# A change to a kernel

A Trainium2 kernel in Tile. Each change is traced through the code before it is run; then its result is given, and at the end why.

## The inputs

From the reference program:

~~~python
D_MODEL = 1024
BATCH = 1
SEQ = 512
DEPTH = 2
N_A_LAYERS = DEPTH // 2
N_B_LAYERS = DEPTH - N_A_LAYERS
CHUNK = 128
GMLP_WIDTH = 2 * D_MODEL
GMLP_GROUPS = 16
GMLP_GROUP_DIM = GMLP_WIDTH // GMLP_GROUPS
N_HEADS = 16
HEAD_DIM = D_MODEL // N_HEADS
Q_BLOCK = 128
FFN_HIDDEN = -(-8 * D_MODEL // (3 * 256)) * 256
EPS = 1e-6
kernel_name = "yoco_gmlp_fox_adaln_sandwich"
_drawn_inputs = setup_inputs
def setup_inputs(seed: int = 0) -> dict:
    key = jax.random.key(seed)
    ks = jax.random.split(key, 26)
    D, F, GW = D_MODEL, FFN_HIDDEN, GMLP_WIDTH
    def nrm(k, shape, scale):
        return jax.random.normal(k, shape, jnp.float32) * scale
    def gain(k, shape):
        return 1.0 + nrm(k, shape, 0.05)
    return {
        "x": nrm(ks[0], (BATCH, SEQ, D), 1.0),
        "c": nrm(ks[1], (BATCH, D), 1.0),
        "ada_w": nrm(ks[2], (DEPTH, D, 6 * D), 0.5 * D ** -0.5),
        "ada_b": nrm(ks[3], (DEPTH, 6 * D), 0.01),
        "pre_mix_g": gain(ks[4], (DEPTH, D)),
        "post_mix_g": gain(ks[5], (DEPTH, D)),
        "pre_ffn_g": gain(ks[6], (DEPTH, D)),
        "post_ffn_g": gain(ks[7], (DEPTH, D)),
        "ffn_w_gu": nrm(ks[8], (DEPTH, D, 2 * F), D ** -0.5),
        "ffn_w_down": nrm(ks[9], (DEPTH, F, D), F ** -0.5),
        "a_w_in": nrm(ks[10], (N_A_LAYERS, D, 2 * GW), D ** -0.5),
        "a_b_in": nrm(ks[11], (N_A_LAYERS, 2 * GW), 0.01),
        "a_ln_g": gain(ks[12], (N_A_LAYERS, GW)),
        "a_ln_b": nrm(ks[13], (N_A_LAYERS, GW), 0.01),
        "a_w_s": nrm(ks[14], (N_A_LAYERS, GMLP_GROUPS, CHUNK, CHUNK), 0.5 * CHUNK ** -0.5),
        "a_b_s": 1.0 + nrm(ks[15], (N_A_LAYERS, GMLP_GROUPS, CHUNK), 0.1),
        "a_w_out": nrm(ks[16], (N_A_LAYERS, GW, D), GW ** -0.5),
        "kv_ada_w": nrm(ks[17], (D, 2 * D), 0.5 * D ** -0.5),
        "kv_ada_b": nrm(ks[18], (2 * D,), 0.01),
        "kv_norm_g": gain(ks[19], (D,)),
        "kv_w": nrm(ks[20], (D, 2 * D + N_HEADS), D ** -0.5),
        "kv_b_f": jax.random.uniform(ks[21], (N_HEADS,), jnp.float32, 1.0, 5.0),
        "k_norm_g": gain(ks[22], (HEAD_DIM,)),
        "b_w_qg": nrm(ks[23], (N_B_LAYERS, D, 2 * D), D ** -0.5),
        "b_q_norm_g": gain(ks[24], (N_B_LAYERS, HEAD_DIM)),
        "b_w_o": nrm(ks[25], (N_B_LAYERS, D, D), D ** -0.5),
    }
def setup_inputs(seed=0):
    import zlib
    import numpy as np
    out = dict(_drawn_inputs(seed))
    spreads = {}
    factors = {'pre_mix_g': 2.991,
     'post_ffn_g': 2.765,
     'a_b_in': 8.0,
     'a_ln_g': 8.0,
     'a_ln_b': 55.33,
     'kv_ada_b': 8.0,
     'kv_norm_g': 4.006,
     'k_norm_g': 8.0,
     'b_q_norm_g': 6.878}
    for name, (base, spread) in spreads.items():
        noise = np.random.default_rng([zlib.crc32(name.encode()), seed]).standard_normal(out[name].shape)
        drawn = base * np.exp(spread * noise) if base else spread * noise
        out[name] = __import__('jax').numpy.asarray(drawn.astype(out[name].dtype))
    for name, factor in factors.items():
        out[name] = (out[name] * factor).astype(out[name].dtype)
    return out
~~~

## The kernel

This version passes the check below. Parts that the changes do not touch are left out, as marked.

~~~python
from collections import deque
from contextlib import ExitStack
import concourse.bass as bass
import concourse.tile as tile
from concourse import mybir
from concourse.masks import make_identity
from concourse._compat import with_exitstack
F32 = mybir.dt.float32
F32R = mybir.dt.float32r
I32 = mybir.dt.int32
BF16 = mybir.dt.bfloat16
AF = mybir.ActivationFunctionType
ALU = mybir.AluOpType
AX = mybir.AxisListType
PSUM = bass.MemoryType.PSUM
P = 128
D = 1024
S = 512
NT = S // P
KT = D // P
GW = 2048
NG = 16
FF = 2816
NF = FF // P
NH = 16
HD = 64
EPS = 1e-6
BIG = 1.0e30
RSQ_MAGIC = float(0x5F3759DF)
C_ADAB = 0
C_KVB = 96
C_PREM = 112
C_POSTM = 128
C_PREF = 144
C_POSTF = 160
C_KVG = 176
C_BS = 184
NCOL = 200
VF_W = (352, 344, 344)
VF_O = (0, 352, 696)
ORDER = (
    "f f B f f f g t1 C f t0 f f V t2 t3 s0 f s1 f f f v0 v1 H s2 s3 v2 z0 v3 f f",
    "f z1 f R L t1 t3 g f f t0 f t2 f T s0 s1 f f f f v0 s2 s3 v1 v2 v3",
)
TRANS_BANK = "aapp"
def f32(ap):
    return ap.bitcast(F32)
@with_exitstack
def tile_yoco_trunk(ctx: ExitStack, tc: tile.TileContext, x, c, cols, ada_t, kv_ada_t,
                    w_in0, w_in, b_in, ln_g, ln_b, ws_t, w_out, w_gu, w_down,
                    w_k, w_vf, w_q, w_gate, w_o, kqn, bf, out):
    nc = tc.nc
    sub, add, mul = ALU.subtract, ALU.add, ALU.mult
    TT, TS, STT = nc.vector.tensor_tensor, nc.vector.tensor_scalar, nc.vector.scalar_tensor_tensor
    ACT, MM = nc.scalar.activation, nc.tensor.matmul
    const = ctx.enter_context(tc.tile_pool(name="const", bufs=1))
    small = ctx.enter_context(tc.tile_pool(name="small", bufs=2))
    hp = ctx.enter_context(tc.tile_pool(name="hp", bufs=16))
    wp = ctx.enter_context(tc.tile_pool(name="wp", bufs=2))
    acc = ctx.enter_context(tc.tile_pool(name="acc", bufs=4, space=PSUM))
    aux = ctx.enter_context(tc.tile_pool(name="aux", bufs=2, space=PSUM))
    dram = ctx.enter_context(tc.tile_pool(name="dram", bufs=2, space=bass.MemoryType.DRAM))
    c_bc = const.tile([P, D], F32, name="c_bc")
    c_row = small.tile([1, D], F32, name="c_row", tag="t4", bufs=2)
    nc.sync.dma_start(c_row, c)
    colv = const.tile([P, NCOL], F32, name="colv")
    nc.sync.dma_start(colv, cols)
    xs = []
    def load_x(pool, **kw):
        for n in range(NT):
            xs.append(pool.tile([P, D], F32, name=f"x{n}", **kw))
            nc.sync.dma_start(xs[n], x[n * P:(n + 1) * P, :])
    ident = const.tile([P, P], F32, name="ident")
    make_identity(nc, ident)
    identr = const.tile([P, P], F32R, name="identr")
    nc.vector.tensor_copy(identr, ident)
    ones = const.tile([P, P], F32, name="ones")
    nc.vector.memset(ones, 1.0)
    ACT(c_row, c_row, AF.Silu)
    c_ps = [aux.tile([P, 512], F32, name="ps_s") for j in range(2)]
    for j in range(2):
        MM(c_ps[j], ones[0:1, :], c_row[:, j * 512:(j + 1) * 512], start=True, stop=True)
    def raw_tile():
        return wp.tile([P, 1024], F32, name="raw", tag="raw", bufs=3)
    def load_split(src, width=1024, lo_eng=nc.vector, pool=None, bufs=2, slot=1024, hi_eng=None,
                   tag=None):
        raw = raw_tile()
        nc.sync.dma_start(raw[:, :width], src)
        pool = pool or wp
        hi = pool.tile([P, slot], F32R, name="whi", tag=tag or "whi", bufs=bufs)
        if hi_eng is None:
            ACT(hi[:, :width], raw[:, :width], AF.Copy)
        else:
            hi_eng.tensor_copy(hi[:, :width], raw[:, :width])
        lo = pool.tile([P, slot], F32R, name="wlo", tag=tag or "wlo", bufs=bufs)
        lo_eng.tensor_tensor(lo[:, :width], raw[:, :width], f32(hi[:, :width]), sub)
        return hi, lo
    def cols_of(hl_, nw):
        return lambda j: tuple(t[:, j * nw:(j + 1) * nw] for t in hl_)
    def load_split_h(src):
        raw = raw_tile()
        nc.sync.dma_start(raw, src)
        parts = []
        for j in range(2):
            hi = hp.tile([P, S], F32R, name="hT")
            ACT(hi, raw[:, j * 512:(j + 1) * 512], AF.Copy)
            lo = hp.tile([P, S], F32R, name="hT")
            TT(lo, raw[:, j * 512:(j + 1) * 512], f32(hi), sub)
            parts.append((hi, lo))
        return lambda j: parts[j]
    def rsqrt(dst, s0, s1, width):
        m, t, q = (small.tile([P, 32], F32, name=f"rs_{i}", bufs=3)[:, :width] for i in range(3))
        if s1 is None:
            TS(m, s0, EPS, None, add)
        else:
            STT(m, s0, EPS, s1, add, add)
        TS(dst.bitcast(I32), m.bitcast(I32), -0.5, RSQ_MAGIC, mul, add)
        TT(t, dst, dst, mul)
        TT(t, t, m, mul)
        TS(q, t, 0.375, -1.25, mul, add)
        TT(q, q, t, mul)
        STT(dst, q, 1.875, dst, add, mul)
        TT(t, dst, dst, mul)
        STT(t, t, -0.5, m, mul, mul)
        STT(dst, t, 1.5, dst, add, mul)
    def rsqrt1(dst, s0, s1, width=1, keep=lambda ins: ins, between=lambda: None):
        m, t = (small.tile([P, 2], F32, name=f"rq_{i}", bufs=3)[:, :width] for i in range(2))
        if s1 is None:
            keep(TS(m, s0, EPS, None, add))
        else:
            STT(m, s0, EPS, s1, add, add)
        keep(ACT(t, m, AF.Sqrt))
        between()
        keep(nc.vector.reciprocal(dst, t))
        keep(TT(t, dst, dst, mul))
        keep(STT(t, t, -0.5, m, mul, mul))
        keep(STT(dst, t, 1.5, dst, add, mul))
    bg = deque()
    def run_bg(k=1):
        for _ in range(k):
            if bg:
                bg.popleft()()
    bgp = []
    def ada_block(src, dst):
        raw = bgp[-1].tile([P, 1024], F32, name="rawb", bufs=1) if bgp else raw_tile()
        nc.sync.dma_start(raw, src)
        nc.vector.tensor_tensor_reduce(raw, raw, c_bc, 1.0, 0.0, mul, add, dst)
    def ada_src(which, blk):
        kind, layer, j = which
        return kv_ada_t[j, blk] if kind == "kv" else ada_t[layer, j, blk]
    def ada_bias(which):
        kind, layer, j = which
        o = C_KVB + 8 * j if kind == "kv" else C_ADAB + 48 * layer + 8 * j
        return colv[:, o:o + 8]
    def pair_cols(name, w_scale, w_shift, c_gain):
        a = const.tile([P, KT], F32, name=f"A_{name}")
        b = const.tile([P, KT], F32, name=f"B_{name}")
        for blk in range(KT):
            bg.append(lambda blk=blk: ada_block(ada_src(w_scale, blk), a[:, blk:blk + 1]))
        for blk in range(KT):
            bg.append(lambda blk=blk: ada_block(ada_src(w_shift, blk), b[:, blk:blk + 1]))
        def fin():
            TT(a, a, ada_bias(w_scale), add)
            STT(a, a, 1.0, colv[:, c_gain:c_gain + 8], add, mul)
            TT(b, b, ada_bias(w_shift), add)
        bg.append(fin)
        return a, b
    def gate_row(name, w_gate_, c_gain, defer=False):
        g = const.tile([P, KT], F32, name=f"g_{name}")
        box = []
        for blk in range(KT):
            bg.append(lambda blk=blk: ada_block(ada_src(w_gate_, blk), g[:, blk:blk + 1]))
        def fin():
            TT(g, g, ada_bias(w_gate_), add)
            TT(g, g, colv[:, c_gain:c_gain + 8], mul)
            row = const.tile([P, D], F32, name="grow", tag="grow", bufs=1)
            box.append(row)
            d = dram.tile([1, D], F32, name="gd")
            nc.sync.dma_start(d.rearrange("o (p k) -> (o p) k", k=KT), g)
            nc.sync.dma_start(row, d.partition_broadcast(P))
        if defer:
            return box, fin
        bg.append(fin)
        return box
    edge = {}
    def behind_norm():
        es = ExitStack()
        for e in "AD":
            es.enter_context(tc.issue_after(edge[e].ins))
        return es
    def new_h():
        hh = [hp.tile([P, S], F32R, name="hT") for _ in range(2 * KT)]
        return hh[:KT], hh[KT:]
    def evac_h(h, kt, cs, src, a, b, full_eng, hi_eng, lo_eng, full=None):
        hi, lo = h[0][kt][:, cs], h[1][kt][:, cs]
        w = cs.stop - cs.start
        if full is None:
            full = small.tile([P, w], F32, name="hfull", tag="t2" if w == S else "hf", bufs=3 if w == S else 4)
        if full_eng is nc.scalar:
            edge["A"] = ACT(full, src, AF.Identity, bias=b[:, kt:kt + 1], scale=a[:, kt:kt + 1])
        else:
            edge["D"] = TS(full, src, a[:, kt:kt + 1], b[:, kt:kt + 1], mul, add)
        if hi_eng is nc.scalar:
            ACT(hi, full, AF.Copy)
        else:
            nc.vector.tensor_copy(hi, full)
        last = lo_eng.tensor_tensor(lo, full, f32(hi), sub)
        if lo_eng is nc.vector:
            edge["D"] = last
    def x_scaled(n, r):
        xr = small.tile([P, D], F32, name="xr", tag="t4", bufs=2)
        ACT(xr, xs[n], AF.Copy, scale=r[:, n:n + 1])
        return xr
    def prenorm_half(half, r, h, a, b, keep=None):
        xr = [x_scaled(2 * half + j, r) for j in range(2)]
        cs = slice(half * 256, half * 256 + 256)
        for kp in range(KT // 2):
            ps = aux.tile([P, 2, 256], F32, name="ps_x", tag="ps_s" if kp % 2 else "ps_t")
            for i in range(2):
                kt = 2 * kp + i
                for j in range(2):
                    nc.tensor.transpose(ps[:, i, j * P:(j + 1) * P], xr[j][:, kt * P:(kt + 1) * P], ident)
            for i in range(2):
                evac_h(h, 2 * kp + i, cs, ps[:, i, :], a, b, (nc.scalar, nc.vector)[kp % 2], nc.vector,
                       nc.vector if kp % 2 and i else nc.gpsimd)
            if keep is not None:
                nc.scalar.copy(keep[kp][:, :, cs], ps)
    def moving(srcs, kts, nw, lhs, evac, width=1024, tail=0, tail_load=None, groups=None,
               extra=None, n_bg=1):
        banks = {}
        npc = len(srcs)
        per = kts // npc
        def mms(i, n, piece):
            if n not in banks:
                banks[n] = acc.tile([P, 512], F32, name="acc")[:, :nw]
            for j in range(per):
                kt = i * per + j
                lh, ll = lhs(kt, n)
                wh, wl = piece(j)
                MM(banks[n], lh, wh, start=kt == 0, stop=False)
                MM(banks[n], lh, wl, start=False, stop=False)
                MM(banks[n], ll, wh, start=False, stop=kt == kts - 1)
        for i in range(npc - tail):
            piece = cols_of(load_split(srcs[i], width), nw)
            if extra:
                extra(i)
            run_bg(n_bg)
            for n in range(NT):
                mms(i, n, piece)
                if i == npc - 1:
                    evac(n, banks[n])
        if tail:
            held = []
            for i in range(npc - tail, npc):
                held.append((i, tail_load(i - (npc - tail), srcs[i])))
            for grp in groups or [[n] for n in range(NT)]:
                for i, piece in held:
                    for n in grp:
                        mms(i, n, piece)
                        if i == npc - 1:
                            evac(n, banks[n])
    def sumsq(src, dst):
        junk = small.tile([P, 512], BF16, name="junk", tag="junk", bufs=1)
        ACT(junk[:, :src.shape[-1]], src, AF.Square, scale=D ** -0.5, accum_out=dst)
    def first_half(y0, ss, row):
        def evac(n, ps):
            TT(y0[:, n, :], ps, row()[:, 0:512], mul)
            sumsq(ps, ss[:, 2 * n:2 * n + 1])
        return evac
    def residual(n, y0, ps, ss, row, sx, raw=1):
        sumsq(ps, ss[:, 2 * n + 1:2 * n + 2])
        y1 = small.tile([P, 512], F32, name="y1", bufs=1)
        r = small.tile([P, 1], F32, name="rpost")
        def gain():
            TT(y1, ps, row[:, raw * 512:raw * 512 + 512], mul)
# ... lines 276 to 285 left out
    def xrs(n, sx, r):
        rsqrt1(r[:, n:n + 1], sx[:, 2 * n:2 * n + 1], sx[:, 2 * n + 1:2 * n + 2])
    def hl(h):
        return lambda kt, n: (h[0][kt][:, n * P:(n + 1) * P], h[1][kt][:, n * P:(n + 1) * P])
    def down(src, td, qa, qb, fp, fd, row, done):
        H = 256
        NP = NF // 2
        TAIL = 4
        ss = fd.tile([P, 2 * NT], F32, name="ss")
        Z, X = ([acc.tile([P, 512], F32, name="acc") for _ in range(2)] for _ in range(2))
        Y, W = ([aux.tile([P, 512], F32, name="ps_x", tag=t) for _ in range(2)] for t in ("ps_t", "ps_s"))
        def held_tile(name, dt=F32):
            return fp.tile([P, 2, 512], dt, name=name, tag="qa", bufs=NP)
        def halves(*srcs):
            r = raw_tile()
            for z, sr in enumerate(srcs):
                nc.sync.dma_start(r[:, z * 512:z * 512 + 512], sr)
            return [r[:, z * 512:z * 512 + 512] for z in range(len(srcs))]
        def parts(w, held=False):
            if not held:
                hi, lo = (hp.tile([P, S], F32R, name="hT") for _ in range(2))
            else:
                q = held_tile("wq", F32R)
                hi, lo = q[:, 0], q[:, 1]
            ACT(hi, w, AF.Copy)
            TT(lo, w, f32(hi), sub)
            return hi, lo
        def parts_q(*qs, held=False):
            if held:
                q = fp.tile([P, 2, 512], F32R, name="qh", tag="qb", bufs=NP)
                hi, lo = q[:, 0], q[:, 1]
            else:
                hi, lo = (wp.tile([P, 1024], F32R, name=t, tag=t, bufs=2) for t in ("whi", "wlo"))
# ... lines 319 to 326 left out
        def prod(bank, a, w, start, stop):
            (ah, al), (wh, wl) = a, w
            MM(bank, ah, wh, start=start, stop=False, skip_group_check=True)
            MM(bank, ah, wl, start=False, stop=False, skip_group_check=True)
            MM(bank, al, wh, start=False, stop=stop, skip_group_check=True)
        def b21(i):
            return src[0, i, :, 512:]
        def b22(i):
            return src[1, i, :, 512:]
# ... lines 336 to 355 left out
        V = [aux.tile([P, 512], F32, name="ps_x", tag="ps_t") for _ in range(2)]
# ... lines 357 to 367 left out
        def second(t):
            n = 2 + t
            TT(uw[t], V[t].unsqueeze(1).broadcast_to([P, 2, 512]), uw[t], add)
            sumsq(uw[t][:, 1], ss[:, 2 * n:2 * n + 1])
            TT(uw[t][:, 1], uw[t][:, 1], g[:, 512:], mul)
            done(n, uw[t][:, 0], uw[t][:, 1], ss, g)
# ... lines 374 to 379 left out
        held = []
# ... lines 381 to 400 left out
    def weight_sums(src, i, td):
# ... lines 402 to 404 left out
        t13 = [small.tile([P, S], F32, name="t13", tag="t2", bufs=3) for _ in range(2)]
        t24 = small.tile([P, 2, S], F32, name="t24", tag="t4", bufs=2)
# ... lines 407 to 413 left out
    def ffn(layer, h, row, done, fast=False):
        H = 256
        with tc.tile_pool(name=f"ffn{layer}", bufs=1) as fp:
            if fast:
                qa, qb = [], []
                td = [dram.tile([P, 4, 512], F32, name=f"td{i}", bufs=1) for i in range(NF // 2)]
            FIRST = 3
            late, n_late = ("qb", NF // 2) if fast else ("hid", NF)
            hid = [[], []]
            def new_hid(m):
                if fast and m % 2 == 0:
                    for q, tag in ((qa, "qa"), (qb, "qb")):
                        q.append(fp.tile([P, 4, H], F32, name=tag, tag=tag, bufs=NF // 2))
                elif not fast:
                    t = fp.tile([P, 2, S], F32R, name="hid", bufs=NF)
                    for q in range(2):
                        hid[q].append(t[:, q])
            with tc.tile_pool(name=f"fw{layer}", bufs=2) as fw:
                bgp.append(fw)
                def prods(bank, w, cs, off):
                    hi, lo = w
                    o = bank[:, off:off + cs.stop - cs.start]
                    todo = [(kt, z) for kt in range(KT) for z in range(3)]
                    if cs.stop - cs.start < S:
                        todo.sort(key=lambda q: q[1] == 2)
                    for i, (kt, z) in enumerate(todo):
                        ks = slice(kt * P, kt * P + P)
                        MM(o, (hi, hi, lo)[z][:, ks], h[z == 1][kt][:, cs], start=i == 0, stop=i == 3 * KT - 1)
                def act(m, g, u, cs):
                    if cs.start == 0:
                        new_hid(m)
                    sg = fw.tile([P, S], F32, name="sg")[:, cs]
# ... lines 446 to 455 left out
                def sums(i):
                    a22, s1, s2, a11 = (qa[i][:, z] for z in range(4))
                    a21, s3, s4, a12 = (qb[i][:, z] for z in range(4))
                    for o, x0, x1, op in ((s1, a21, a22, add), (s2, s1, a11, sub), (s3, a11, a21, sub), (s4, a12, s2, sub)):
                        nc.gpsimd.tensor_tensor(o, x0, x1, op)
                ws = [[load_split(w_gu[layer, m, j], pool=(wp, fw, fp)[m], tag=(None, None, late)[m],
                                  bufs=(2, 2, n_late)[m]) for j in range(2)] for m in range(FIRST)]
                for half in range(2):
                    cs = slice(half * 256, half * 256 + 256)
                    for m in range(FIRST):
                        b = acc.tile([P, 512], F32, name="acc")
# ... lines 467 to 472 left out
                for m in range(FIRST, NF):
                    ps = []
                    for j in range(2):
                        w = load_split(w_gu[layer, m, j], pool=(wp, fw)[m % 2])
                        b = acc.tile([P, 512], F32, name="acc")
# ... lines 478 to 493 left out
            with tc.tile_pool(name=f"fd{layer}", bufs=1) as fd:
                y0 = fd.tile([P, NT, 512], F32, name="y0")
                ss = fd.tile([P, 2 * NT], F32, name="ss")
# ... lines 497 to 501 left out
    def boundary(sx, rst, box, a, b, keep=None):
        def done(n, ps, y0, ss, row):
            with tc.high_priority():
                residual(n, y0[:, n, :], ps, ss, row, sx)
                xrs(n, sx, rst)
                if n == 1:
                    box.append(new_h())
                if n % 2:
                    prenorm_half(n // 2, rst, box[0], a, b, keep() if keep else None)
        return done
    def startup():
        A = const.tile([P, KT], F32, name="A_m0")
        B = const.tile([P, KT], F32, name="B_m0")
        rst = const.tile([P, NT], F32, name="rst0")
        sx = const.tile([P, NT], F32, name="sx0")
        b1 = const.tile([P, KT], F32, name="b1")
        h = new_h()
        banks = []
        with tc.tile_pool(name="x0", bufs=1) as x0:
# ... lines 521 to 523 left out
            def ss_act(n):
                junk = small.tile([P, D], F32, name="junk0", tag="t4", bufs=2)
                pin(ACT(junk, xs[n], AF.Square, scale=D ** -0.5, accum_out=sx[:, n:n + 1]))
            def ss_dve(n):
                junk = small.tile([P, D], F32, name="junk0", tag="t4", bufs=2)
                pin(nc.vector.tensor_tensor_reduce(junk, xs[n], xs[n], 1.0 / D, 0.0, mul, add, sx[:, n:n + 1]))
            def cond(kt, j):
                raw = x0.tile([P, 1024], F32, name="raw0", bufs=6)
                nc.sync.dma_start(raw, ada_t[0, 1 - j, kt])
                pin(nc.vector.tensor_tensor_reduce(raw, raw, c_bc, 1.0, 0.0, mul, add, (A, B)[j][:, kt:kt + 1]))
            def weights(kt):
                ks = slice(kt, kt + 1)
                STT(A[:, ks], A[:, ks], b1[:, ks], colv[:, C_PREM + kt:C_PREM + kt + 1], add, mul)
                TT(B[:, ks], B[:, ks], ada_bias(("a", 0, 0))[:, ks], add)
                return load_split(w_in0[kt], lo_eng=nc.gpsimd, hi_eng=nc.vector)
            xt = x0.tile([P, KT, S], F32, name="xt")
            def to_xt(n, k4s=(0, 1)):
                for k4 in k4s:
                    ps = aux.tile([P, 4, P], F32, name="ps_x", tag=("ps_t", "ps_s")[(n + k4) % 2])
                    for i in range(4):
                        kt = 4 * k4 + i
                        nc.tensor.transpose(ps[:, i, :], xs[n][:, kt * P:(kt + 1) * P], ident)
                    pin(nc.scalar.copy(xt[:, 4 * k4:4 * k4 + 4, n * P:(n + 1) * P], ps))
            def c_half(j):
                pin(nc.scalar.copy(c_bc[:, j * 512:(j + 1) * 512], c_ps[j]))
            ss_act(0)
            tiny = small.tile([P, 1], F32, name="rpost")
# ... lines 551 to 568 left out
            for kt in range(KT):
                hi, lo = w
                if kt == 0:
                    ACT(h[0][0], xt[:, 0, :], AF.Identity, bias=B[:, 0:1], scale=A[:, 0:1])
                    full = small.tile([P, S], F32, name="hfull", tag="t2", bufs=3)
# ... lines 574 to 583 left out
                if kt == 0:
                    banks = [acc.tile([P, 512], F32, name="acc") for _ in range(4)]
                    banks += [aux.tile([P, 512], F32, name="ps_x", tag=t) for t in ("ps_t", "ps_s") for _ in range(2)]
# ... lines 587 to 601 left out
    A, B = pair_cols("f0", ("a", 0, 4), ("a", 0, 3), C_PREF)
    with tc.tile_pool(name="gm1", bufs=1) as g1:
      with tc.tile_pool(name="gm", bufs=1) as gp:
        vh = g1.tile([P, NG, NT, P], F32R, name="vh")
        vl = g1.tile([P, NG, NT, P], F32R, name="vl")
        bns = gp.tile([P, NT, 4, 6], F32, name="bns")
        ss = g1.tile([P, 2 * NT], F32, name="ss")
        def zchunk(j, stats, banks=None):
            bias = gp.tile([P, 512], F32, name="bias", bufs=2)
            nc.sync.dma_start(bias, b_in[:, j * 512:(j + 1) * 512].partition_broadcast(P))
            zt = gp.tile([P, NT, 512], F32, name="uv", tag="uv", bufs=5)
            def evac(n, ps):
                TT(zt[:, n, :], ps, bias, add)
                ACT(zt[:, n, :], zt[:, n, :], AF.Gelu_apprx_tanh)
                if stats:
                    nc.vector.bn_stats(bns[:, n, j - 4, :], zt[:, n, :])
# ... lines 618 to 625 left out
        mv = gp.tile([P, NT, 2], F32, name="mv")
        rstd = gp.tile([P, NT], F32, name="rstd")
# ... lines 628 to 630 left out
        def lnorm(j):
            gr = gp.tile([P, 512], F32, name="lng")
            nc.sync.dma_start(gr, ln_g[:, j * 512:(j + 1) * 512].partition_broadcast(P))
            br = gp.tile([P, 512], F32, name="lnb")
            nc.sync.dma_start(br, ln_b[:, j * 512:(j + 1) * 512].partition_broadcast(P))
            def tile_n(n):
                t = v[j][:, n, :]
                TS(t, t, mv[:, n, 0:1], rstd[:, n:n + 1], sub, mul)
                TT(t, t, gr, mul)
                TT(t, t, br, add)
                t4 = t.rearrange("p (g c) -> p g c", c=P)
                ACT(vh[:, 4 * j:4 * j + 4, n, :], t4, AF.Copy)
                TT(vl[:, 4 * j:4 * j + 4, n, :], t4, f32(vh[:, 4 * j:4 * j + 4, n, :]), sub)
# ... lines 644 to 646 left out
        def ws_prep(q):
            raw = raw_tile()
            nc.sync.dma_start(raw[:, :512], ws_t[:, q * 512:(q + 1) * 512])
            r3 = raw[:, :512].rearrange("s (g t) -> s g t", t=P)
            nc.gpsimd.affine_select(r3, r3, pattern=[[0, 4], [1, P]], compare_op=ALU.is_ge,
                                    fill=0.0, base=0, channel_multiplier=-1)
            hi = gp.tile([P, 4, P], F32R, name="wsh", bufs=2)
            lo = gp.tile([P, 4, P], F32R, name="wsl", bufs=2)
            ACT(hi, r3, AF.Copy)
            TT(lo, r3, f32(hi), sub)
            wsp[q] = (hi, lo)
        ys, ylast = {}, [None]
        def spatial(g):
            if g % 4 == 0:
                ws_prep(g // 4)
            hi, lo = wsp[g // 4]
            ps = aux.tile([P, NT, P], F32, name="ps_s")
            MM(ps, hi[:, g % 4], vh[:, g], start=True, stop=False)
            MM(ps, hi[:, g % 4], vl[:, g], start=False, stop=False)
            MM(ps, lo[:, g % 4], vh[:, g], start=False, stop=True)
            yt = gp.tile([P, NT, P], F32, name="ytok", bufs=2)
            ylast[0] = STT(yt, ps, colv[:, C_BS + g:C_BS + g + 1],
                u[g // 4][:, :, (g % 4) * P:(g % 4 + 1) * P], add, mul)
            ys[g] = yt
        def ytrans(g):
            ps = aux.tile([P, NT, P], F32, name="ps_t")
            for n in range(NT):
                nc.tensor.transpose(ps[:, n, :], ys[g][:, n, :], ident)
            ACT(vh[:, g], ps, AF.Copy)
            TT(vl[:, g], ps, f32(vh[:, g]), sub)
        banks = [None] * NT
        def wout0(g):
            if g % 2 == 0:
                wsp["w"] = load_split(w_out[0, g // 2])
                with tc.issue_after(ylast[0].ins):
                    run_bg(2)
            hi, lo = wsp["w"]
            cs = slice((g % 2) * 512, (g % 2) * 512 + 512)
            for n in range(NT):
                if g == 0:
                    banks[n] = acc.tile([P, 512], F32, name="acc")
# ... lines 688 to 699 left out
      xp = ctx.enter_context(tc.tile_pool(name="xp", bufs=1, side="right"))
      with tc.tile_pool(name="gmy", bufs=1) as gp:
        y0 = gp.tile([P, NT, 512], F32, name="y0")
# ... lines 703 to 706 left out
        rst = const.tile([P, NT], F32, name="rst1")
        sx = const.tile([P, 2 * NT], F32, name="sx1")
        hbox = []
        d0 = boundary(sx, rst, hbox, A, B)
        moving([w_out[1, i] for i in range(8)], NG, 512, lambda kt, n: (vh[:, kt, n, :], vl[:, kt, n, :]),
               lambda n, ps: d0(n, ps, y0, ss, g_m0[0]), tail=5,
               tail_load=lambda i, src: cols_of(load_split(src, pool=gp, bufs=5), 512),
               extra=lambda i: load_x(xp) if i == 2 else None)
    g_f0 = gate_row("f0", ("a", 0, 5), C_POSTF)
# ... lines 716 to 719 left out
    rst2 = const.tile([P, NT], F32, name="rst2")
    sx2 = const.tile([P, 2 * NT], F32, name="sx2")
    kbox = []
    kp = {}
    def keep():
        if not kp:
            kp["ctx"] = tc.tile_pool(name="attk", bufs=1, side="right")
            ap = kp["ctx"].__enter__()
            kp["t"] = [ap.tile([P, 2, S], F32, name=f"keep{i}") for i in range(4)]
        return kp["t"]
    ffn(0, hbox[0], lambda: (run_bg(100), g_f0[0])[1], boundary(sx2, rst2, kbox, Ak, Bk, keep))
    keep = kp["t"]
    with tc.tile_pool(name="att", bufs=1) as tp:
        v = tp.tile([P, NT, D], F32, name="v")
        kn, qn = ([tp.tile([P, NT, 512], F32, name=f"{s_}{j}", tag="qk", bufs=4) for j in range(2)] for s_ in "kq")
        fl = tp.tile([P, NT, NH], F32, name="fl")
        ss = tp.tile([P, 2 * NT], F32, name="ss")
        bfr = tp.tile([P, NH], F32, name="bfr")
        nc.sync.dma_start(bfr, bf.partition_broadcast(P))
        def evac_vf(j, n, ps):
            if j == 0:
                TT(fl[:, n, :], ps[:, :NH], bfr, add)
                nc.scalar.copy(v[:, n, 0:336], ps[:, NH:352])
            else:
                nc.scalar.copy(v[:, n, VF_O[j] - NH:VF_O[j] - NH + 344], ps)
        hk = hl(kbox[0])
        with tc.tile_pool(name="attw", bufs=6) as aw:
            def vf_src(j, i):
                return w_vf[i, :, 2 * VF_O[j]:2 * VF_O[j] + 2 * VF_W[j]]
            held = {}
            for j in range(2):
                for i in range(4):
                    w = VF_W[j]
                    held[j, i] = cols_of(load_split(vf_src(j, i), 2 * w, pool=aw if j or i > 1 else None,
                                                    bufs=6 if j or i > 1 else 2, slot=704 if j or i > 1 else 1024), w)
            for grp in ((0, 1), (2, 3)):
                for j in range(2):
                    banks = [acc.tile([P, 512], F32, name="acc") for _ in grp]
# ... lines 758 to 768 left out
        dT = [tp.tile([4 * NH, S], F32R, name=f"dT{z}") for z in range(2)]
        with tc.tile_pool(name="dtmp", bufs=1) as dt:
            ls = dt.tile([P, NT * NH], F32, name="ls")
            ea = dt.tile([P, NT * NH], F32, name="ea")
            sq = dt.tile([P, NT * NH], F32, name="sq")
            pl = dt.tile([P, NT * NH], F32, name="pl")
            flf = fl.rearrange("p n h -> p (n h)")
            ACT(ea, flf, AF.Abs)
            ACT(ea, ea, AF.Exp, scale=-1.0)
            TS(pl, ea, 2.0, None, add)
            nc.vector.reciprocal(pl, pl)
# ... lines 780 to 786 left out
            TT(pl, pl, ea, mul)
            STT(ls, flf, 0.0, pl, ALU.min, sub)
            tri = dt.tile([P, P], F32, name="tri")
            nc.gpsimd.memset(tri, 1.0)
            nc.gpsimd.affine_select(tri, tri, pattern=[[1, P]], compare_op=ALU.is_ge, fill=0.0,
                                    base=0, channel_multiplier=-1)
            psd = [aux.tile([P, NT, NH], F32, name="ps_s") for _ in range(2)]
            for t, w in zip(psd, (ones, tri)):
                MM(t.rearrange("p n h -> p (n h)"), w, ls, start=True, stop=True)
            tot = dt.tile([P, NT, NH], F32, name="tot")
# ... lines 797 to 799 left out
            dd = dt.tile([P, NT, NH], F32, name="dd")
            TT(dd, psd[1], tot, add)
            dq, dk = (dt.tile([P, NT, NH, 4], F32R, name=f"d{s_}") for s_ in "qk")
            one16 = ones[:, 0:NT * NH].rearrange("p (n h) -> p n h", h=NH)
            nc.vector.tensor_copy(dq[:, :, :, 0], dd)
            TT(dq[:, :, :, 1], dd, f32(dq[:, :, :, 0]), sub)
            for i in (2, 3):
                nc.vector.tensor_copy(dq[:, :, :, i], one16)
                nc.vector.tensor_copy(dk[:, :, :, i], f32(dq[:, :, :, i - 2]))
                TS(dk[:, :, :, i - 2], one16, -1.0, None, mul)
            for z, t in enumerate((dk, dq)):
                ps = aux.tile([P, NT, P], F32R, name="ps_t")
                for n in range(NT):
                    nc.tensor.transpose(ps[:4 * NH, n, :], t[:, n].rearrange("p h j -> p (h j)"), identr)
                nc.vector.tensor_copy(dT[z], f32(ps[:4 * NH].rearrange("p n c -> p (n c)")))
        kqr = tp.tile([P, 2, HD], F32, name="kqr")
        nc.sync.dma_start(kqr, kqn.rearrange("a b -> (a b)").unsqueeze(0).partition_broadcast(P))
        kq = tp.tile([P, HD], F32, name="kq")
        STT(kq, kqr[:, 0], -HD ** -0.5, kqr[:, 1], mul, mul)
        kqc = tp.tile([P, 1], F32, name="kqc")
        nc.vector.tensor_copy(kqr, kq.unsqueeze(1).broadcast_to([P, 2, HD]))
        ps = aux.tile([P, P], F32, name="ps_t")
        nc.tensor.transpose(ps, kqr.rearrange("p a d -> p (a d)"), ident)
        nc.vector.tensor_copy(kqc, ps[:, 0:1])
        def headnorm(dst, isq):
            s8 = tp.tile([P, NT, 8], F32, name="s8", bufs=2)
            r8 = tp.tile([P, NT, 8], F32, name="r8", bufs=2)
            def evac(n, ps, j):
                sqt = small.tile([P, 8, HD], F32, name="sqt", tag="t2", bufs=3)
                nc.scalar.copy(dst[j][:, n, :], ps)
                ACT(sqt, ps.rearrange("p (h d) -> p h d", d=HD), AF.Square, scale=HD ** -0.5)
                nc.vector.tensor_reduce(s8[:, n], sqt, AX.X, add)
                if n == NT - 1:
                    rsqrt(r8.rearrange("p n h -> p (n h)"), s8.rearrange("p n h -> p (n h)"), None, NT * 8)
                    for m in range(NT):
                        t3 = dst[j][:, m, :].rearrange("p (h d) -> p h d", d=HD)
                        (nc.gpsimd if isq and j else nc.vector).tensor_tensor(
                            t3, t3, r8[:, m].unsqueeze(2).broadcast_to([P, 8, HD]), mul)
            return evac
        ek, eq = headnorm(kn, False), headnorm(qn, True)
        for j in range(2):
            moving([w_k[j, i] for i in range(4)], KT, 512, hl(kbox[0]),
# ... lines 842 to 845 left out
        for kt in range(KT):
            if kt % 2 == 0:
                full2 = small.tile([P, 2, S], F32, name="full2", tag="t4", bufs=2)
            evac_h(h, kt, slice(0, S), keep[kt // 2][:, kt % 2, :], A1, B1, nc.scalar, nc.vector, nc.gpsimd,
                   full2[:, kt % 2, :])
        kp["ctx"].__exit__(None, None, None)
        outer = tp
        core = tc.tile_pool(name="att2", bufs=1)
        tp = core.__enter__()
        mask = tp.tile([P, S], F32, name="mask")
        nc.gpsimd.memset(mask, 0.0)
        nc.gpsimd.affine_select(mask[:, S - P:], mask[:, S - P:], pattern=[[-1, P]], compare_op=ALU.is_ge,
                                fill=BIG, base=0, channel_multiplier=1)
        sel = tp.tile([4, P], F32R, name="sel")
        selT = tp.tile([P, 4], F32R, name="selT")
        nc.vector.memset(f32(selT), 0.0)
        for e in range(2):
            for i in (e, 2 + e):
                nc.vector.memset(f32(selT[e * HD:(e + 1) * HD, i:i + 1]), 0.5)
        ps = aux.tile([P, P], F32R, name="ps_t")
        nc.tensor.transpose(ps[:4], selT, identr)
        nc.vector.tensor_copy(sel, f32(ps[:4]))
        pt3 = [tp.tile([P, 256], F32R, name=f"pt3_{a}") for a in range(2)]
        for a in range(2):
            nc.vector.memset(f32(pt3[a][:, 0:P]), 0.0)
        st = {}
        def pair(t, p_):
            return t[p_ // 4][:, :, p_ % 4 * P:(p_ % 4 + 1) * P]
        def flat(t):
            return t.rearrange("p n c -> p (n c)")
        def pin(ins):
            tc.keep_in_program_order(ins)
        fill = deque()
        def filler(k):
            for _ in range(k):
                if fill:
                    fill.popleft()()
        def gate_mm(p_):
            hi, lo = load_split(w_gate[p_], lo_eng=nc.gpsimd, hi_eng=nc.vector)
            box = []
            def step(kt, z):
                if not box:
                    box.append(acc.tile([P, 512], F32, name="acc"))
                cs = slice(kt * P, kt * P + P)
                pin(MM(box[0], (hi, hi, lo)[z][:, cs], h[z == 1][kt], start=kt + z == 0,
                       stop=kt == KT - 1 and z == 2))
                if kt == KT - 1 and z == 2:
                    ge = tp.tile([P, S], F32, name="ge", bufs=2)
                    pin(ACT(ge, box[0], AF.Tanh, scale=0.5))
                    st["ge", p_] = ge
            fill.extend(lambda kt=kt, z=z: step(kt, z) for kt in range(KT) for z in range(3))
        def prep_v(p_):
            cs2 = slice(p_ * P, (p_ + 1) * P)
            vv = tp.tile([P, NT, 4, HD], F32R, name="vv", bufs=2)
            v4 = v[:, :, cs2].rearrange("p n (h d) -> p n h d", d=HD)
            pin(ACT(vv[:, :, 0::3, :], v4, AF.Copy))
            pin(nc.gpsimd.tensor_tensor(vv[:, :, 1:3, :], v4, f32(vv[:, :, 0::3, :]), sub))
            st["vv", p_] = vv
            st["ls", p_] = tp.tile([P, NT, 2], F32, name="lsum", bufs=2)
        def stack(z, p_):
            ps = aux.tile([P, NT, P], F32, name="ps_z", tag=("ps_t", "ps_s")[z])
            for n in range(NT):
                pin(nc.tensor.transpose(ps[:, n, :], pair((kn, qn)[z], p_)[:, n, :], ident))
            for e in range(2):
                i = 2 * p_ + e
                hs = slice(e * HD, (e + 1) * HD)
                src = flat(ps)[hs]
                t1 = tp.tile([P, S], F32R, name=f"st{z}1", bufs=2)
                t2 = tp.tile([HD + 4, S], F32R, name=f"st{z}2", bufs=2)
                nc.sync.dma_start(f32(t2[HD:]), f32(dT[z][4 * i:4 * i + 4]))
                if z:
                    hi, dup, lo = (t1[HD:], t2[:HD], t1[:HD]) if e else (t2[:HD], t1[HD:], t1[:HD])
                    pin(ACT(hi, src, AF.Copy))
                    pin(TT(lo, src, f32(hi), sub))
                else:
                    hi, dup, lo = t1[hs], t1[(1 - e) * HD:(2 - e) * HD], t2[:HD]
                    pin(ACT(hi, src, AF.Copy, scale=kqc[hs]))
                    pin(STT(lo, src, kqc[hs], f32(hi), mul, sub))
                pin(nc.gpsimd.tensor_copy(dup, f32(hi)))
                st["kq"[z], i] = t1, t2
        def score(i, n):
            p_, e = divmod(i, 2)
            (k1, k2), (q1, q2) = st["k", i], st["q", i]
            ns = slice(n * P, n * P + P)
            w = (n + 1) * P
            wm = max(w, 256)
            ps = aux.tile([P, 512], F32, name="ps_s")
            pin(MM(ps[:, :wm], q1[:, ns], k1[:, :wm], start=True, stop=False))
            pin(MM(ps[:, :wm], q2[:, ns], k2[:, :wm], start=False, stop=True))
            t = tp.tile([P, w], F32, name=f"pr{n}")
            mn = small.tile([P, 1], F32, name="mn", bufs=4)
            pin(nc.vector.tensor_tensor_reduce(t, ps[:, :w], mask[:, S - w:], 1.0, BIG, add, ALU.min, mn))
            pin(ACT(t, t, AF.Exp, bias=mn, scale=-1.0, accum_out=st["ls", p_][:, n, e:e + 1]))
            st["pr", i, n] = t
        def trans(i, j):
            if TRANS_BANK[j] == "a":
                ps = acc.tile([P, 512], F32, name="acc")
            else:
                ps = aux.tile([P, 512], F32, name="ps_t")
            for n in range(j, NT):
                pin(nc.tensor.transpose(ps[:, n * P:(n + 1) * P], st["pr", i, n][:, j * P:(j + 1) * P], ident))
            lc = j * P
            if j == NT - 1:
                hi, lo, o, lc0 = pt3[0][:, P:], pt3[1][:, P:], pt3, 256
            else:
                o = [tp.tile([P, S - lc], F32R, name=f"pt{j}_{a}") for a in range(2)]
                hi, lo, lc0 = o[0], o[1], lc
            pin(ACT(hi, ps[:, lc:], AF.Copy))
            pin(TT(lo, ps[:, lc:], f32(hi), sub))
            st["pt", i, j] = o, lc0
        def pv(i, j):
            p_, e = divmod(i, 2)
            vv = st["vv", p_]
            if j == 0:
                st["po", i] = acc.tile([P, 512], F32, name="acc")
            po = st["po", i]
            o, lc = st.pop(("pt", i, j))
            for a in range(2):
                pin(MM(po[:, lc:], vv[:, j, 2 * e:2 * e + 2, :].rearrange("p a d -> p (a d)"), o[a],
                       start=j + a == 0, stop=j == NT - 1 and a == 1))
        def gather(i):
            p_, e = divmod(i, 2)
            hs, ot = (slice(e_ * HD, (e_ + 1) * HD) for e_ in (e, 1 - e))
            o, po3 = out_cols(p_), st.pop(("po", i)).rearrange("p (n c) -> p n c", c=P)
            pin(nc.scalar.copy(o[hs], po3[ot]))
            pin(TT(o[hs], o[hs], po3[hs], add))
        def inv_rows(p_):
            rl = small.tile([P, NT, 2], F32, name="rl")
            pin(nc.vector.reciprocal(rl, st.pop(("ls", p_))))
            r4 = small.tile([P, NT, 4], F32R, name="r4")
            pin(nc.vector.tensor_copy(r4[:, :, 0:2], rl))
            pin(TT(r4[:, :, 2:4], rl, f32(r4[:, :, 0:2]), sub))
            st["r4", p_] = r4
        def inv_trans(p_):
            r4 = st.pop(("r4", p_))
            ps = aux.tile([P, NT, P], F32R, name="ps_t")
            for n in range(NT):
                pin(nc.tensor.transpose(ps[:4, n, :], r4[:, n, :], identr))
            rt = small.tile([4, S], F32R, name="rt", tag="t2", bufs=3)
            pin(nc.scalar.copy(rt, f32(flat(ps[:4]))))
            st["rt", p_] = rt
        def inv_bc(p_):
            pb = aux.tile([P, 512], F32, name="ps_s")
            pin(MM(pb, sel, st.pop(("rt", p_)), start=True, stop=True))
            ge = st["ge", p_]
            pin(STT(ge, ge, 1.0, pb, add, mul))
        oh, ol = [], []
        def out_cols(p_):
            return v[:, :, p_ * P:(p_ + 1) * P]
        def close(p_, eng=nc.gpsimd):
            o = out_cols(p_)
            pin(eng.tensor_tensor(o, o, st.pop(("ge", p_)).rearrange("p (n c) -> p n c", c=P), mul))
        def close_hl(p_, eng=nc.gpsimd):
            o = out_cols(p_)
            if p_ % 4 == 0:
                for t in (oh, ol):
                    t.append(outer.tile([P, NT, 512], F32R, name="oh", tag="qk", bufs=4))
            pin(nc.vector.tensor_copy(pair(oh, p_), o))
            pin(eng.tensor_tensor(pair(ol, p_), o, f32(pair(oh, p_)), sub))
        moving([w_q[0, i] for i in range(4)], KT, 512, hl(h), lambda n, ps: eq(n, ps, 0), n_bg=0)
        prep_v(0)
        def first(i):
            if i == 2:
                stack(0, 0)
                stack(1, 0)
            if i == 3:
                for n in range(NT):
                    score(0, n)
        moving([w_q[1, i] for i in range(4)], KT, 512, hl(h), lambda n, ps: eq(n, ps, 1), n_bg=0, extra=first)
        gate_mm(0)
        for i in range(NH):
            p_, e = divmod(i, 2)
            nx, more = i + 1 < NH, p_ + 1 < NH // 2
            for tok in ORDER[e].split():
                z = int(tok[1:] or 0)
                tok = tok[0]
                if tok == "f":
                    filler(1)
                elif tok == "z" and more:
                    stack(z, p_ + 1)
                elif tok == "s" and nx:
                    score(i + 1, z)
                elif tok == "t":
                    trans(i, z)
                elif tok == "v":
                    pv(i, z)
                elif tok == "g" and i:
                    gather(i - 1)
                elif tok == "B" and p_:
                    inv_bc(p_ - 1)
                elif tok == "C" and p_:
                    close(p_ - 1)
                elif tok == "H" and p_ > 1:
                    close_hl(p_ - 2)
                elif tok == "V" and more:
                    prep_v(p_ + 1)
                elif tok == "L" and more:
                    gate_mm(p_ + 1)
                elif tok == "R":
                    inv_rows(p_)
                elif tok == "T":
                    inv_trans(p_)
            if i == NH - 1:
# ... lines 1049 to 1055 left out
        with tc.tile_pool(name="wo", bufs=1) as wo:
            y0 = wo.tile([P, NT, 512], F32, name="y0")
            rst3 = const.tile([P, NT], F32, name="rst3")
            sx3 = const.tile([P, 2 * NT], F32, name="sx3")
# ... lines 1060 to 1062 left out
            def po(kt, n):
                return tuple(pair(t, kt)[:, n, :] for t in (oh, ol))
            held = [[cols_of(load_split(w_o[j, i], pool=(wp, wo)[int(i > 1 or j)], bufs=2 if not j and i < 2 else 6), 512)
                     for i in range(4)] for j in range(2)]
            for grp in ((0, 1), (2, 3)):
                for j in range(2):
                    for n in grp:
                        bank = acc.tile([P, 512], F32, name="acc")
# ... lines 1071 to 1081 left out
    def store(n, ps, y0, ss, row):
        residual(n, y0, ps, ss, row, None, 0)
    ffn(1, fbox[0], lambda: (run_bg(100), g_f1[0])[1], store, True)
def kernel(**inputs):
# ... lines 1086 to 1090 left out
    I = {k: np.asarray(v) for k, v in inputs.items()}
    def colize(a):
        return a.reshape(-1, P).T
    def moving_pieces(w, nw=512):
        k, n = w.shape
        t = w.reshape(k // 256, 2, P, n // nw, nw)
        return t.transpose(3, 0, 2, 1, 4).reshape(n // nw, k // 256, P, 2 * nw)
    def stationary_pieces(w):
        k, n = w.shape
        return w.reshape(k // P, P, n // P, P).transpose(2, 1, 0, 3).reshape(n // P, P, k)
    def vf_pieces(w):
        outp = []
        for o, wd in zip(VF_O, VF_W):
            outp.append(moving_pieces(w[:, o:o + wd], wd)[0])
        return np.concatenate(outp, axis=2)
    ada = I["ada_w"].reshape(2, D, 6, KT, P).transpose(0, 2, 3, 4, 1).copy()
# ... lines 1107 to 1110 left out
    def spread(a):
        return a.reshape(-1, P, KT).transpose(0, 2, 1)
# ... lines 1113 to 1117 left out
    gu = I["ffn_w_gu"]
    w_gu = np.stack([np.stack([stationary_pieces(gu[l][:, :FF]), stationary_pieces(gu[l][:, FF:])], axis=1)
                     for l in range(2)])
    kvw = I["kv_w"]
    vf = np.concatenate([kvw[:, 2 * D:], kvw[:, D:2 * D]], axis=1)
    qg = I["b_w_qg"][0]
    arrs = {
# ... lines 1125 to 1136 left out
        "w_gu": w_gu,
        "w_down": np.stack([moving_pieces(I["ffn_w_down"][l]) for l in range(2)]),
        "w_k": moving_pieces(kvw[:, :D]),
        "w_vf": vf_pieces(vf),
        "w_q": moving_pieces(qg[:, :D]),
        "w_gate": stationary_pieces(qg[:, D:]),
        "w_o": moving_pieces(I["b_w_o"][0]),
        "kqn": np.stack([I["k_norm_g"].reshape(HD), I["b_q_norm_g"].reshape(HD)]),
        "bf": I["kv_b_f"].reshape(1, NH),
    }
    nc = _bacc.Bacc("TRN2", target_bir_lowering=False, num_devices=1, dynamic_dma_scratch_size=1024)
    feed, args = {}, []
    for name, a in arrs.items():
        a = np.ascontiguousarray(a)
        feed[f"in_{name}"] = a
        args.append(nc.dram_tensor(f"in_{name}", a.shape, _mybir.dt.from_np(a.dtype), kind="ExternalInput").ap())
    o = nc.dram_tensor("out_0", (S, D), F32, kind="ExternalOutput").ap()
# ... lines 1154 to 1158 left out
~~~

## The check

Each version is built for the chip and then run in the instruction-level simulator with its race detector on. The run must end, and the outputs must be finite and agree with the reference within bounds. A version can fail by a data race, a semaphore race, a deadlock, NaN or inf, wrong values, a read of memory that it has not written, or a refusal by the build. The simulator fills memory that was never written with NaN and refuses most reads of bytes that still belong to an earlier tile. Tile gives a tile its slot at its first write; tiles of one tag take their slots in the order in which the code first writes them, while other ready work may be reordered; a deadlock over slots is found when the kernel is built.

## Change 1, to the kernel above

~~~diff
--- before.py
+++ after.py
@@ -39,8 +39,8 @@
 VF_W = (352, 344, 344)
 VF_O = (0, 352, 696)
 ORDER = (
-    "f f B f f f g t1 C f t0 f f V t2 t3 s0 f s1 f f f v0 v1 H s2 s3 v2 z0 v3 f f",
-    "f z1 f R L t1 t3 g f f t0 f t2 f T s0 s1 f f f f v0 s2 s3 v1 v2 v3",
+    "s0 s1 s2 f f s3 B t3 t2 t1 t0 g f f f f C f f f f Z f V f f f f f v0 v1 L v2 v3",
+    "R f t2 t0 f t1 f f t3 H f g f f T f s0 v0 s1 v1 s2 s3 v2 v3",
 )
 TRANS_BANK = "aapp"
 def f32(ap):
@@ -881,7 +881,7 @@
                 if fill:
                     fill.popleft()()
         def gate_mm(p_):
-            hi, lo = load_split(w_gate[p_], lo_eng=nc.gpsimd, hi_eng=nc.vector)
+            hi, lo = load_split(w_gate[p_], lo_eng=nc.gpsimd, hi_eng=nc.gpsimd)
             box = []
             def step(kt, z):
                 if not box:
@@ -898,31 +898,33 @@
             cs2 = slice(p_ * P, (p_ + 1) * P)
             vv = tp.tile([P, NT, 4, HD], F32R, name="vv", bufs=2)
             v4 = v[:, :, cs2].rearrange("p n (h d) -> p n h d", d=HD)
-            pin(ACT(vv[:, :, 0::3, :], v4, AF.Copy))
+            pin(nc.gpsimd.tensor_copy(vv[:, :, 0::3, :], v4))
             pin(nc.gpsimd.tensor_tensor(vv[:, :, 1:3, :], v4, f32(vv[:, :, 0::3, :]), sub))
             st["vv", p_] = vv
             st["ls", p_] = tp.tile([P, NT, 2], F32, name="lsum", bufs=2)
-        def stack(z, p_):
-            ps = aux.tile([P, NT, P], F32, name="ps_z", tag=("ps_t", "ps_s")[z])
-            for n in range(NT):
-                pin(nc.tensor.transpose(ps[:, n, :], pair((kn, qn)[z], p_)[:, n, :], ident))
+        def stack(p_):
+            src = []
+            for t, tag in ((kn, "ps_t"), (qn, "ps_s")):
+                ps = aux.tile([P, NT, P], F32, name="ps_z", tag=tag)
+                for n in range(NT):
+                    pin(nc.tensor.transpose(ps[:, n, :], pair(t, p_)[:, n, :], ident))
+                src.append(flat(ps))
             for e in range(2):
                 i = 2 * p_ + e
-                hs = slice(e * HD, (e + 1) * HD)
-                src = flat(ps)[hs]
-                t1 = tp.tile([P, S], F32R, name=f"st{z}1", bufs=2)
-                t2 = tp.tile([HD + 4, S], F32R, name=f"st{z}2", bufs=2)
-                nc.sync.dma_start(f32(t2[HD:]), f32(dT[z][4 * i:4 * i + 4]))
-                if z:
-                    hi, dup, lo = (t1[HD:], t2[:HD], t1[:HD]) if e else (t2[:HD], t1[HD:], t1[:HD])
-                    pin(ACT(hi, src, AF.Copy))
-                    pin(TT(lo, src, f32(hi), sub))
-                else:
-                    hi, dup, lo = t1[hs], t1[(1 - e) * HD:(2 - e) * HD], t2[:HD]
-                    pin(ACT(hi, src, AF.Copy, scale=kqc[hs]))
-                    pin(STT(lo, src, kqc[hs], f32(hi), mul, sub))
-                pin(nc.gpsimd.tensor_copy(dup, f32(hi)))
-                st["kq"[z], i] = t1, t2
+                hs, ot = slice(e * HD, (e + 1) * HD), slice((1 - e) * HD, (2 - e) * HD)
+                (k1, q1), (k2, q2) = ([tp.tile([w, S], F32R, name=f"{s_}{j}", bufs=2) for s_ in "kq"]
+                                      for j, w in ((1, P), (2, HD + 4)))
+                for z, t in enumerate((k2, q2)):
+                    nc.sync.dma_start(f32(t[HD:]), f32(dT[z][4 * i:4 * i + 4]))
+                qh, qd = (q1[HD:], q2[:HD]) if e else (q2[:HD], q1[HD:])
+                k, q = (x[hs] for x in src)
+                pin(ACT(k1[hs], k, AF.Copy, scale=kqc[hs]))
+                pin(ACT(qh, q, AF.Copy))
+                pin(STT(k2[:HD], k, kqc[hs], f32(k1[hs]), mul, sub))
+                pin(TT(q1[:HD], q, f32(qh), sub))
+                pin(nc.gpsimd.tensor_copy(k1[ot], f32(k1[hs])))
+                pin(nc.gpsimd.tensor_copy(qd, f32(qh)))
+                st["k", i], st["q", i] = (k1, k2), (q1, q2)
         def score(i, n):
             p_, e = divmod(i, 2)
             (k1, k2), (q1, q2) = st["k", i], st["q", i]
@@ -1000,14 +1002,13 @@
             if p_ % 4 == 0:
                 for t in (oh, ol):
                     t.append(outer.tile([P, NT, 512], F32R, name="oh", tag="qk", bufs=4))
-            pin(nc.vector.tensor_copy(pair(oh, p_), o))
+            pin(eng.tensor_copy(pair(oh, p_), o))
             pin(eng.tensor_tensor(pair(ol, p_), o, f32(pair(oh, p_)), sub))
         moving([w_q[0, i] for i in range(4)], KT, 512, hl(h), lambda n, ps: eq(n, ps, 0), n_bg=0)
         prep_v(0)
         def first(i):
             if i == 2:
-                stack(0, 0)
-                stack(1, 0)
+                stack(0)
             if i == 3:
                 for n in range(NT):
                     score(0, n)
@@ -1021,8 +1022,8 @@
                 tok = tok[0]
                 if tok == "f":
                     filler(1)
-                elif tok == "z" and more:
-                    stack(z, p_ + 1)
+                elif tok == "Z" and more:
+                    stack(p_ + 1)
                 elif tok == "s" and nx:
                     score(i + 1, z)
                 elif tok == "t":
~~~

### Trace

1. The diff, hunk by hunk.
- `ORDER`: both strings are rewritten. Row 0 now opens with `s0 s1 s2 f f s3`, ahead of `t3 t2 t1 t0`. The two tokens `z0`/`z1` become one `Z`, and `L` moves to row 0. Tags touched include `pr0`..`pr3`, `ps_s`, `ps_t`, `acc`, `pt{j}`.
- `gate_mm`: the high part of `whi` is now written by gpsimd from `raw`, both SBUF.
- `prep_v`: the first write of `vv` goes to gpsimd.
- `stack(p_)`: the k and q halves are built in one call, with tiles `k1`, `q1`, `k2`, `q2` (bufs=2) and banks `ps_t` and `ps_s`.
- `close_hl`: the copy into `oh` goes to `eng`.
- `first`: one `stack(0)` replaces two calls.
- Dispatch: `Z` calls `stack(p_ + 1)`.

2. New gpsimd operands. `hi_eng.tensor_copy(hi[:, :width], raw[:, :width])`, the `vv` copy, the `oh` copy and the two duplicate copies `k1[ot]` and `qd` all read and write SBUF. The Trainium skill's GPSIMD page denies this engine PSUM only, and `raw`, `v`, `whi`, `vv`, `oh`, `k1`, `q1`, `q2` are all SBUF tiles. The PSUM sources `k` and `q` are read by ACT, STT and TT with one PSUM tensor each. Legal.

3. `stack` coverage. For e=0: `hs`=0:64 and `ot`=64:128. `k1[0:64]` is scaled k and `k1[64:128]` its copy; `qh`=`q2[:64]`, `qd`=`q1[64:128]`, and `q1[:64]` holds the low part. For e=1: `k1[64:]` is written, then `k1[:64]` copied; `qh`=`q1[64:]`, `qd`=`q2[:64]`, low part in `q1[:64]`. `k2[:64]` gets the low part of k, and rows 64 to 67 of `k2` and `q2` come by DMA from `dT`. Every byte that `score` reads is written. The comprehension yields `(k1, q1)` for j=1 and `(k2, q2)` for j=2, and the store `(k1, k2), (q1, q2)` fits the unpacking in `score`. Names match.

4. Are the operands of each score ready? At i=2p the tokens `s` use head 2p+1, whose tiles `stack(p)` made. At i=2p+1 they use head 2p+2, made by `Z` in row 0 one trip earlier, and `V` there makes `lsum`. `Z` comes after all four scores of head 2p+1, so the two slots of `k1` and its fellows have had all their readers issued earlier. This closes.

5. Filler count. Row 0 has 2+4+4+1+5 = 16 `f`, row 1 has 1+1+2+1+2+1 = 8, together 24, which is 8 × 3 steps of one `gate_mm`. `L` comes after the 16th, so 8 steps of the current pair remain and are popped in row 1. `ge` of pair p is therefore written before `B` of the next row 0. `whi` has two slots, so the next pair's can be written while the older pair's is still read. This closes.

6. Row 0 runs the scores of head i+1 ahead of the transposes of head i. Does `pr` have room for two heads? The line is `t = tp.tile([P, w], F32, name=f"pr{n}")`, with no bufs. `tp` was rebound by `core = tc.tile_pool(name="att2", bufs=1)` and `tp = core.__enter__()`, so each of `pr0`..`pr3` has one slot. If all four shared one tag, the starting four scores could not coexist, so the tag follows the name. The diff leaves `score` alone here.

7. First trip by hand. `first(3)` runs `score(0,0)`..`score(0,3)`: `pr0`..`pr3` now hold head 0. Their last readers are in `trans`: `for n in range(j, NT)` transposes `st["pr", i, n]`. So `pr0` is read last by t0; `pr1` by t0, t1; `pr2` by t0 to t2; `pr3` by t0 to t3. The loop starts with i=0, e=0:
- `s0`: two pinned MMs into a `ps_s` bank, then the pinned `tensor_tensor_reduce(t, ps[:, :w], ...)`, the first write of a new `pr0`. It needs the only `pr0` slot, held until the transpose of t0 on head 0 has read it.
- `s1`: MMs into the other `ps_s` bank; its reduce queues behind the first on VectorE.
- `s2`: a third `ps_s` tile. `aux` has bufs=2, so its MM needs the `s0` bank released, which takes the `s0` reduce having read it.
- t0 comes only after `s3 B t3 t2 t1`.

8. Can the transposes of t0 get ahead? `score` and `trans` wrap all their instructions in `pin`, that is `tc.keep_in_program_order(ins)`. On TensorE the MMs of `s2` therefore stand before the transposes of t3, t2, t1 and t0. The cycle is: reduce of `s0` (VectorE) waits for the t0 transpose (TensorE); that stands behind the MM of `s2`; that waits for a `ps_s` bank; that waits for the reduce of `s0`. Nothing else frees the bank or the slot: head 0's `pr0` has no reader left but t0.

9. Would the cycle vanish with a little luck in scheduling? t3 comes first of the transposes and its `TT(lo, ...)` is pinned behind the waiting reduce on VectorE; t3 and t2 take the two `ps_t` banks. The `ps_s` cycle alone is enough, though. In the old rows every `s` stood behind all four `t` of its trip: row 0 had `t1 ... t0 ... t2 t3 s0`, so the single slots were already read. The new row 1 (`t2 t0 t1 t3` and only then `s0`) still keeps that rule; only row 0 breaks it.

10. The other places. In row 0, t3, t2 take `ps_t` and t1, t0 `acc` by `TRANS_BANK`, while `po` of the previous head is read by `g` afterwards: at most `po`, one gate bank and two transpose banks, four in `acc`. `close_hl` at `H` in row 1 comes after `C` of the earlier pair in row 0. Lines 1049 to 1055 are left out and are not needed. No second fault showed.

11. Weighing. The slot cycle is certain on every schedule that honours the pins, lies in the first trip of the head loop, and is found when slots are assigned at the build, before any value can be computed. The forecast is a deadlock over the single `pr0` slot together with the two `ps_s` banks.

Verdict before the run: it deadlocks (chance of passing: 3 in 100).

### Result

The version deadlocked.

~~~text
DeadlockException: Deadlock detected!
Tile k2_6785 (needed by I-6787, InstDMACopy from kernel.py::918) is waiting for a slot of tag 'k2' (without tag= or offset=, a tile's tag is its name) of pool 'att2' (bufs=2); all of that tag's slots are held by k2_6563, k2_6773.
Tile q2_6786 (needed by I-6788, InstDMACopy from kernel.py::918) is waiting for a slot of tag 'q2' (without tag= or offset=, a tile's tag is its name) of pool 'att2' (bufs=2); all of that tag's slots are held by q2_6564, q2_6774.
Tile ps_s_6708 (needed by I-6709, InstMatmult from kernel.py::935) is waiting for a slot of tag 'ps_s' (without tag= or offset=, a tile's tag is its name) of pool 'aux' (bufs=2); all of that tag's slots are held by ps_s_6694, ps_s_6701.
Tile whi_7033 (needed by I-7034, InstTensorCopy from kernel.py::94) is waiting for a slot of tag 'whi' (without tag= or offset=, a tile's tag is its name) of pool 'wp' (bufs=2); all of that tag's slots are held by whi_6690, whi_6812.
Tile raw_7700 (needed by I-7701, InstDMACopy from kernel.py::88) is waiting for a slot of tag 'raw' (without tag= or offset=, a tile's tag is its name) of pool 'wp' (bufs=3); all of that tag's slots are held by raw_7031, raw_7252, raw_7477.
Tile pr0_6697 (needed by I-6699, InstCustomDveAnt from kernel.py::939) is waiting for a slot of tag 'pr0' (without tag= or offset=, a tile's tag is its name) of pool 'att2' (bufs=1); all of that tag's slots are held by pr0_6606.
If the tiles on a line above must be live at the same time, raise bufs= for their tag or give some of them another tag.
  line 1155, in kernel: with _tile.TileContext(nc) as tc:
~~~

## Trying a fix

Steps 6 to 8 found it: `pr0_6697` waits for the single slot held by `pr0_6606`, while `ps_s_6708` waits for `ps_s_6694` or `ps_s_6701`. The new row 0 keeps two heads' scores live, so each `pr{n}` needs a second slot; more `ps_s` banks would not supply it.

~~~diff
--- before.py
+++ after.py
@@ -935,5 +935,5 @@
             pin(MM(ps[:, :wm], q1[:, ns], k1[:, :wm], start=True, stop=False))
             pin(MM(ps[:, :wm], q2[:, ns], k2[:, :wm], start=False, stop=True))
-            t = tp.tile([P, w], F32, name=f"pr{n}")
+            t = tp.tile([P, w], F32, name=f"pr{n}", bufs=2)
             mn = small.tile([P, 1], F32, name="mn", bufs=4)
             pin(nc.vector.tensor_tensor_reduce(t, ps[:, :w], mask[:, S - w:], 1.0, BIG, add, ALU.min, mn))
~~~

The reduces of head 2p+1 take the second slots, so the banks drain and TensorE reaches t3. Row 1 transposes that head before the scores of the next pair, so no third slot is needed. The risk is space: four tiles of 512 to 2048 bytes add 5 KiB per partition. The printed pools sum to about 212 KiB before this, which leaves room if most of the 224 KiB is usable; the order of `acc`, `k1` and `qk` closes. Chance of passing: 85 in 100.

The patched version passed the check.

The patched version passed, so the second slots break the ring and fit the pools. The try says that each `pr{n}` needs a second slot, but the run does not show that: all four tags were doubled together, and no smaller set was tried. It was not run on a chip. The patch cures the fault and keeps all of the change, at the price of 5 KiB per partition. Moving every `s` of row 0 behind `t0` should also remove this cycle, since it restores the old rule, but would give up the early scores; it was not run. The forecast's sum of about 212 KiB is an estimate: some tiles stand in left-out lines.

## Why change 1 failed

A new tile of a tag, first written while the old tile's last reader still lies ahead, needs a second slot, or another order, if that reader stands, in its engine's pinned order, behind work that cannot go on until the new write is done. A reader that is free to run only makes the write wait. The rule comes from the code: `score` takes one tile per head and `n`, and `pin` keeps the order on each engine. Before the change every `s` of a row stood after all four `t`, so one slot was enough.

On a chip. The build stops while the instructions are being ordered, so no program exists and nothing reaches a chip.

The trace in hindsight. The forecast was right, and by the real cause. Steps 6 to 8 decided it, and they hold: one slot per `pr` tag, `pr0` last read by `t0`, and the pinned matmul of `s2` between.

The failing run left steps 4 and 5 untested; the pass of the patched version, with the same `ORDER`, bears out their readiness and filler counts.

To carry over. When a reordering issues the next head's producers before the last head's readers, count the slots of every tag those producers write and see whether pinned order on one engine puts the releasing reader behind the waiting work.
